# A change to a kernel

A Trainium2 kernel in raw Bass. Each change is traced through the code before it is run; then its result is given, and at the end why.

## The inputs

From the reference program:

~~~python
D_MODEL = 2048
BATCH = 1
SEQ = 256
DEPTH = 2
CHUNK = 64
D_MIX = D_MODEL
N_MIXERS = 4
GROUP_W = D_MIX // N_MIXERS
LRU_HEADS = 4
LRU_BLOCK = GROUP_W // LRU_HEADS
LRU_CONV = 4
LRU_C = 8.0
SCONV_W = 3
GLA_HEADS = 4
GLA_DK = GROUP_W // (2 * GLA_HEADS)
GLA_DV = GROUP_W // GLA_HEADS
GLA_RANK = 16
GLA_TAU = 16.0
ATT_HEADS = 4
ATT_HD = GROUP_W // ATT_HEADS
ATT_PREV_CHUNKS = 8
ATT_BAND = ATT_PREV_CHUNKS + 1
REL_CLIP = 256
N_GROUPS = 4
EXPERTS_PER_GROUP = 4
N_EXPERTS = N_GROUPS * EXPERTS_PER_GROUP
TOP_K = 2
D_EXPERT = D_MODEL // 4
LN_EPS = 1e-5
RMS_EPS = 1e-6
DN_ALPHA = (2 * DEPTH) ** 0.25
DN_BETA = (8 * DEPTH) ** -0.25
IN_SPLITS = (GROUP_W, GROUP_W,
             GROUP_W, GROUP_W, GROUP_W,
             GLA_HEADS * GLA_DK, GLA_HEADS * GLA_DK, GROUP_W, GROUP_W, GLA_RANK,
             GROUP_W, GROUP_W, GROUP_W)
D_IN = sum(IN_SPLITS)
SPLIT_POINTS = tuple(int(p) for p in np.cumsum(IN_SPLITS)[:-1])
~~~

The reference program's inputs, by name, type and shape:

~~~text
x: float32 [1, 256, 2048]
ln0_g: float32 [2048]
ln0_b: float32 [2048]
w_in: float32 [2, 2048, 5648]
conv_a_w: float32 [2, 4, 512]
conv_a_b: float32 [2, 512]
lru_wa: float32 [2, 4, 128, 128]
lru_ba: float32 [2, 512]
lru_wx: float32 [2, 4, 128, 128]
lru_bx: float32 [2, 512]
lru_lam: float32 [2, 512]
conv_b_w: float32 [2, 3, 512]
gla_wa2: float32 [2, 16, 256]
gla_ba2: float32 [2, 256]
gla_norm_w: float32 [2, 512]
att_rel_bias: float32 [2, 4, 513]
w_out: float32 [2, 2048, 2048]
ln1_g: float32 [2, 2048]
ln1_b: float32 [2, 2048]
w_rg: float32 [2, 2048, 4]
b_rg: float32 [2, 4]
w_re: float32 [2, 2048, 16]
b_re: float32 [2, 16]
w_gate: float32 [2, 16, 2048, 512]
w_up: float32 [2, 16, 2048, 512]
w_down: float32 [2, 16, 512, 2048]
ln2_g: float32 [2, 2048]
ln2_b: float32 [2, 2048]
~~~

## The kernel

This version passes the check below. Parts that the changes do not touch are left out, as marked.

~~~python
from contextlib import ExitStack
import numpy as np
import concourse.bass as bass
from concourse import mybir
F32 = mybir.dt.float32
I32 = mybir.dt.int32
U32 = mybir.dt.uint32
ALU = mybir.AluOpType
ACT = mybir.ActivationFunctionType
AX = mybir.AxisListType
P = 128
BLK = 64
# ... lines 13 to 19 left out
C_A = 4096
RANK = 16
ROWS = {"conv_a_w": (0, 16), "conv_a_b": (16, 4), "lru_ba": (20, 4), "lru_bx": (24, 4), "lru_lam": (28, 4),
        "conv_b_w": (32, 12), "gla_ba2": (44, 2), "gla_norm_w": (46, 4)}
NROWS = 50
class Signal:
    def __init__(self, sem, per_layer):
        self.sem, self.per_layer = sem, per_layer
    def at(self, layer, k):
        return layer * self.per_layer + k
def trunk(nc, x, ln0_g, ln0_b, w_in, conv_a_w, conv_a_b, lru_wa, lru_ba, lru_wx, lru_bx, lru_lam, conv_b_w,
          gla_wa2, gla_ba2, gla_norm_w, att_rel_bias, w_out, ln1_g, ln1_b, w_rg, b_rg, w_re, b_re,
          w_gate, w_up, w_down, ln2_g, ln2_b, out):
    _, T, D = x.shape
    L, E = w_gate.shape[0], w_gate.shape[1]
    F = w_gate.shape[3]
    KD = D // P
    KF = F // P
    NT = T // P
    CH = 64
    NC = T // CH
    HEADS = 4
    G = w_rg.shape[2]
    NR = G + E
# ... lines 44 to 52 left out
    LRU_C, TAU = 8.0, 16.0
    ctx = ExitStack()
    with ctx:
        def sb(name, shape, dt=F32):
            return ctx.enter_context(nc.sbuf_tensor(name, shape, dt))
        def semaphore(name):
            return ctx.enter_context(nc.semaphore(name))
        def signal(name, per_layer):
            return Signal(semaphore(name), per_layer)
# ... lines 62 to 64 left out
        def area(kib, words):
            return arena[:, kib * KB:kib * KB + words]
        def unit(kib):
            return area(kib, 1024)
        def blocks(ap, n):
            return ap.rearrange("p (b t) -> p b t", b=n)
        hT = area(0, KD * T).rearrange("p (k t) -> p k t", k=KD)
        mixT = area(16, KD * T).rearrange("p (k t) -> p k t", k=KD)
        a_qT, a_kT, a_v, a_H = unit(32), unit(36), unit(40), unit(44)
        a_P = blocks(area(48, HEADS * 384), HEADS)
        a_PT = blocks(area(54, HEADS * 384), HEADS)
# ... lines 76 to 84 stand in the diff
        c_sq, c_rs = unit(44), unit(48)
        r_x, r_g, r_u, r_r, r_i = unit(52), unit(56), unit(60), unit(40), unit(76)
# ... lines 87 to 93 stand in the diff
        hot = area(36, 2 * S).rearrange("p (t s) -> p t s", t=NT)
        hotw = area(40, 2 * S).rearrange("p (t s) -> p t s", t=NT)
        xe = area(72, KD * BLK).rearrange("p (k s) -> p k s", k=KD)
        hmid, sgate = area(76, 256), area(77, 256)
# ... lines 98 to 104 stand in the diff
        lo_row, hi_row = sb("lo_row", [1, P]), sb("hi_row", [1, P])
        par = sb("par", [P, L, NROWS])
        cs, csn = sb("cs", [P, L, 4]), sb("csn", [P, L, 4])
        cur, cur_cs = sb("cur", [P, NROWS]), sb("cur_cs", [P, 2, 4])
# ... lines 109 to 115 stand in the diff
        stats = sb("stats", [P, NT, 4, 6])
        mv = sb("mv", [P, NT, 2])
        rstd = sb("rstd", [P, NT, 2])
        nmax, rsum = sb("nmax", [P, 2, HEADS]), sb("rsum", [P, 2, HEADS])
        blast = sb("blast", [P, 8])
        def small(at, shape):
            n = int(np.prod(shape))
            ap = arena[:, 48 * KB + at:48 * KB + at + n]
            if len(shape) == 2:
                return ap.rearrange("p (a b) -> p a b", b=shape[1])
            return ap.rearrange("p (a b c) -> p a b c", b=shape[1], c=shape[2])
        lg = small(0, (NT, NR))
# ... lines 128 to 136 left out
        carry = sb("carry", [P, 1])
        tabi = sb("tabi", [P, 4, 16], I32)
        ps = ctx.enter_context(nc.psum_tensor("ps", [P, 8, 512], F32))
        def banks(b, n):
            return ps[:, b:b + n, :].rearrange("p b n -> p (b n)")
        def slab(slot):
            return ring[:, slot, :].rearrange("p (k n) -> p k n", k=KD)
        def slab_down(slot):
# ... lines 145 to 152 stand in the diff
        gb1_loaded, gb2_loaded = signal("gb1_loaded", 32), signal("gb2_loaded", 32)
        stored = semaphore("stored")
        consts = semaphore("consts")
        par_T, par_ready = semaphore("par_T"), semaphore("par_ready")
        sp_in, sp_exp, cs_ready = semaphore("sp_in"), semaphore("sp_exp"), semaphore("cs_ready")
        var_ready, std_ready, xn_ready = (semaphore(n) for n in ("var_ready", "std_ready", "xn_ready"))
        xnT_done, hT_act, hT_dve = (semaphore(n) for n in ("xnT_done", "hT_act", "hT_dve"))
        h_ready = semaphore("h_ready")
        acc_full = signal("acc_full", 2 * (N_IN + N_OUT))
        z_evac = signal("z_evac", 2 * (N_IN - 1))
        res_add = signal("res_add", 2 * N_OUT)
        att_scores, att_max, att_exp, att_prob = (signal(n, 1) for n in ("att_scores", "att_max", "att_exp", "att_prob"))
        att_pT, att_pTs, att_o, att_done = (signal(n, 1) for n in ("att_pT", "att_pTs", "att_o", "att_done"))
        ca_done, ca_evac, la_done, la_abs, la_ln, bc_ready = (
            signal(n, 1) for n in ("ca_done", "ca_evac", "la_done", "la_abs", "la_ln", "bc_ready"))
        exps_ready, qk_ready, bl_ready, dec_ready = (signal(n, 1) for n in ("exps_ready", "qk_ready", "bl_ready", "dec_ready"))
        ke_T, ke_evac, gsc_done, gsc_evac = (signal(n, 1) for n in ("ke_T", "ke_evac", "gsc_done", "gsc_evac"))
        kv_done, state_ready, go_done, sq_ready, ms_done, ms_sqrt, gla_done = (
            signal(n, 1) for n in ("kv_done", "state_ready", "go_done", "sq_ready", "ms_done", "ms_sqrt", "gla_done"))
        u_ready, gates_done, sig_ready, at_ready, om_ready, mult_ready, lru_done, gates_free = (
# ... lines 173 to 178 stand in the diff
        cur_ready = semaphore("cur_ready")
        gath_done = signal("gath_done", KD)
        gath_act, gath_dve = signal("gath_act", KD // 2), signal("gath_dve", KD // 2)
        xe_ready, gu_done, sg_ready, hm_ready, hmT_done, hmT_ready, y_done, yraw_ready, yt_done, y_evac = (
            semaphore(n) for n in ("xe_ready", "gu_done", "sg_ready", "hm_ready", "hmT_done", "hmT_ready", "y_done",
                                   "yraw_ready", "yt_done", "y_evac"))
        yS_done = signal("yS_done", 16)
        yS_act, yS_dve = signal("yS_act", 8), signal("yS_dve", 8)
        sc_done, ffn_add = signal("sc_done", 2 * N_OUT), signal("ffn_add", 2 * N_OUT)
        block = ctx.enter_context(nc.Block())
        def expert_row(eng, row, e):
            hi = {0: S, 1: T // BLK, 2: 4096}[row]
            return eng.value_load(tabi[0:1, row, bass.ds(e, 1)], min_val=1 if row == 1 else 0, max_val=hi)
        def bank_order(head):
            return (head % 2) * 2 + head // 2
        def block_start(first, j):
            return nc.s_assert_within(first + j * BLK, 0, S, skip_runtime_bounds_check_because=
                                      "a block starts at or before its expert's last slot")
        @block.sync
        def _(sp_eng):
            eng = sp_eng
            def load(l, slab_index, slot, halves):
# ... lines 201 to 207 stand in the diff
                    eng.wait_ge(half_used, l * (2 * (FIRST_E + 3 * E)) + max(2 * s + 2, 4))
                    for i in (1, 0):
                        eng.dma_start(slab(s % SLOTS)[:, 8 * i:8 * i + 8, :], src[:, 8 * i:8 * i + 8, :]
                                      ).then_inc(slab_loaded[s % SLOTS][i], 16)
                for c in range(N_OUT):
                    s = N_IN + c
                    src = w_out[bass.ds(l, 1), :, c * 512:c * 512 + 512].rearrange("o (k p) n -> p (o k) n", p=P)
                    load(l, s, s % SLOTS, [(slab(s % SLOTS)[:, 8 * i:8 * i + 8, :], lambda i=i: src[:, 8 * i:8 * i + 8, :])
                                           for i in range(2)])
                with eng.Fori(0, E) as e:
                    eng.wait_ge(half_used, l * (2 * (FIRST_E + 3 * E)) + 2 * (FIRST_E + 3 * e + 1) + 2)
                    for i in range(2):
                        for m, w in enumerate((w_gate, w_up)):
                            src = w.rearrange("l e d f -> (l e) d f")[bass.ds(l * E + e, 1)].rearrange(
                                "o (p k) n -> p (o k) n", k=KD)
                            eng.dma_start(slab(m)[:, 8 * i:8 * i + 8, :], src[:, 8 * i:8 * i + 8, :]
                                          ).then_inc(slab_loaded[m][i], 16)
                    src = w_down.rearrange("l e f d -> (l e) f d")[bass.ds(l * E + e, 1)].rearrange(
# ... lines 226 to 234 stand in the diff
                eng.memset(t[:], 0.0)
            eng.memset(causal[:], 1.0)
# ... lines 237 to 241 left out
            eng.affine_select(out=ident[:], in_=ident[:], compare_op=ALU.not_equal, fill=1.0, base=0,
                              pattern=[[-1, P]], channel_multiplier=1)
            eng.affine_select(out=anti[:], in_=anti[:], compare_op=ALU.not_equal, fill=1.0, base=-(P - 1),
                              pattern=[[1, P]], channel_multiplier=1)
            eng.affine_select(out=before[:], in_=before[:], compare_op=ALU.is_ge, fill=1.0, base=0,
                              pattern=[[-1, P]], channel_multiplier=1)
            eng.affine_select(out=causal[:], in_=causal[:], compare_op=ALU.is_ge, fill=0.0, base=0,
                              pattern=[[1, P]], channel_multiplier=-1)
            eng.iota(slot_iota[:], pattern=[[1, S]], base=0, channel_multiplier=0,
                     allow_small_or_imprecise_dtypes=True)
            eng.iota(desc[:], pattern=[[-1, 4]], base=4, channel_multiplier=0,
                     allow_small_or_imprecise_dtypes=True)
# ... lines 254 to 281 stand in the diff
            for c in range(0, 8, 2):
                eng.wait_ge(xnT_done, (2 * l + 1 + second) * 8 + c + 1)
                for k in (2 * c, 2 * c + 1):
                    last = eng.activation(hT[:, k, :], ps[:, c, (k % 2) * T:(k % 2) * T + T], ACT.Identity,
                                          bias=cur_ln[:, second, 1, k:k + 1],
                                          scale=cur_ln[:, second, 0, k:k + 1])
# ... lines 288 to 293 stand in the diff
                    eng.dma_start(par_rows[l * NROWS + r0:l * NROWS + r0 + n, :],
                                  ap[l].rearrange("k (b c) -> (k b) c", c=P)).then_inc(par_loaded, 16)
                for name, ap in (("conv_a_b", conv_a_b), ("lru_ba", lru_ba), ("lru_bx", lru_bx), ("lru_lam", lru_lam),
                                 ("gla_ba2", gla_ba2), ("gla_norm_w", gla_norm_w)):
# ... lines 298 to 334 stand in the diff
                def evacuate(s, func=ACT.Copy, scale=1.0):
                    d = dest[W_IN[s][0]]
                    for i in range(2):
                        eng.wait_ge(acc_full.sem, acc_full.at(l, 2 * s + i + 1))
                        eng.activation(d[:, i * 512:i * 512 + 512], ps[:, i, :], func, scale=scale
                                       ).then_inc(z_evac.sem, 1)
                evacuate(0, scale=float(P) ** -0.5)
# ... lines 342 to 345 left out
                for hd in range(HEADS):
                    eng.activation(a_P[:, hd, 0:P], ps[:, 2 + hd, 0:P], ACT.Exp, bias=nmax[:, 0, hd:hd + 1],
                                   accum_out=rsum[:, 0, hd:hd + 1])
                    last = eng.activation(a_P[:, hd, P:384], ps[:, 2 + hd, P:384], ACT.Exp, bias=nmax[:, 1, hd:hd + 1],
                                          accum_out=rsum[:, 1, hd:hd + 1])
                last.then_inc(att_exp.sem, 1)
                evacuate(4)
# ... lines 353 to 359 stand in the diff
                               ).then_inc(att_done.sem, 1)
                eng.wait_ge(la_abs.sem, la_abs.at(l, 1))
                eng.activation(c_t1, c_t1, ACT.Exp)
                eng.drain()
                eng.activation(c_t1, c_t1, ACT.Ln, bias=1.0).then_inc(la_ln.sem, 1)
                eng.wait_ge(bc_ready.sem, bc_ready.at(l, 1))
                eng.activation(c_qd, c_bcum, ACT.Exp, scale=1.0 / TAU)
                eng.activation(c_ki, c_bcum, ACT.Exp, scale=-1.0 / TAU)
                eng.activation(c_ke, c_t1, ACT.Exp, scale=1.0 / TAU)
                eng.activation(blast[:], c_bcum.rearrange("p (n c) -> p n c", c=CH)[:, :, CH - 1], ACT.Exp,
                               scale=1.0 / TAU).then_inc(exps_ready.sem, 1)
                evacuate(6)
                eng.wait_ge(ke_T.sem, ke_T.at(l, 1))
                eng.activation(c_keT.rearrange("p t c -> p (t c)"), ps[:, 3, :], ACT.Copy).then_inc(ke_evac.sem, 1)
# ... lines 374 to 382 left out
                eng.activation(c_rs, c_rs, ACT.Sqrt).then_inc(ms_sqrt.sem, 1)
# ... lines 384 to 394 left out
                for b in range(4):
                    eng.activation(r_t[:, b * T:b * T + T], r_r[:, b * T:b * T + T], ACT.Tanh,
                                   scale=cur_cs[:, 0, b:b + 1])
                eng.drain()
                for b in range(4):
                    last = eng.activation(r_r[:, b * T:b * T + T], r_r[:, b * T:b * T + T], ACT.Exp,
                                          scale=cur_cs[:, 1, b:b + 1])
                last.then_inc(at_ready.sem, 1)
                evacuate(9)
                eng.wait_ge(om_ready.sem, om_ready.at(l, 1))
                eng.activation(r_t, r_t, ACT.Sqrt).then_inc(mult_ready.sem, 1)
# ... lines 406 to 412 stand in the diff
                              ).then_inc(router_loaded.sem, 16)
# ... lines 414 to 419 stand in the diff
                    eng.wait_ge(gath_done.sem, gath_done.at(l, k + 1))
                    eng.activation(xgT[:, k, 0:S], ps[:, k % 8, :], ACT.Identity,
# ... lines 422 to 428 stand in the diff
                    with eng.Fori(0, n) as j:
                        eng.wait_ge(gu_done, g0 + j + 2)
                        eng.activation(sgate, ps[:, 0, 0:256], ACT.Silu).then_inc(sg_ready, 1)
                        eng.wait_ge(hmT_done, g0 + j + 1)
                        eng.activation(hmT.rearrange("p q n -> p (q n)"), ps[:, 1, 0:256], ACT.Copy
                                       ).then_inc(hmT_ready, 1)
# ... lines 435 to 440 stand in the diff
                            last = eng.activation(dst[:, c, :, :, bass.ds(block_start(first, j), BLK)], src[:, c], ACT.Copy)
                        last.then_inc(y_evac, 1)
                for c in range(0, 16, 2):
                    eng.wait_ge(yS_done.sem, yS_done.at(l, c + 1))
                    eng.activation(ySort[:, c // 4, (c % 4) * 512:(c % 4) * 512 + 512], ps[:, c % 8, :], ACT.Copy
# ... lines 446 to 452 stand in the diff
            def turn(n):
                eng.wait_ge(xn_ready, (n + 1) * NT)
                for c in range(8):
                    for k in (2 * c, 2 * c + 1):
                        for t in range(NT):
# ... lines 458 to 471 stand in the diff
                n_load = l * PER_SLOT + s // SLOTS + 1
                eng.wait_ge(slab_loaded[slot][0], 16 * n_load)
                eng.wait_ge(slab_loaded[slot][1], 16 * n_load)
                for i in range(2):
                    if s >= 1:
                        eng.wait_ge(z_evac.sem, z_evac.at(l, 2 * (s - 1) + i + 1))
                    if token_major:
                        for k in range(KD):
                            last = eng.matmul(ps[:, i, :], hT[:, k, i * P:i * P + P], w[:, k, :],
                                              start=(k == 0), stop=(k == KD - 1))
                    else:
                        for b in (2 * i, 2 * i + 1):
                            for k in range(KD):
                                last = eng.matmul(ps[:, i, (b % 2) * T:(b % 2) * T + T], w[:, k, b * P:b * P + P],
                                                  hT[:, k, :], start=(k == 0), stop=(k == KD - 1))
                    last.then_inc(acc_full.sem, 1)
# ... lines 488 to 501 stand in the diff
                        for sbk in range(t + 1):
                            o = ps[:, 2 + hd, (t + sbk) * P:(t + sbk) * P + P]
# ... lines 504 to 512 left out
                for hd in range(HEADS):
                    for c in range(3):
# ... lines 515 to 521 stand in the diff
                eng.wait_ge(att_pTs.sem, att_pTs.at(l, 1))
                eng.wait_ge(ca_evac.sem, ca_evac.at(l, 1))
                eng.wait_ge(z_evac.sem, z_evac.at(l, 6))
                v = blocks(a_v, NT)
                for hd in range(HEADS):
# ... lines 527 to 530 left out
                for b in range(2):
                    last = eng.matmul(ps[:, 2, b * T:b * T + T], c_wa2[:, b * P:b * P + P], c_aT, start=True, stop=True)
# ... lines 533 to 599 left out
                for c in range(N_OUT):
# ... lines 601 to 604 left out
                    for t in range(NT):
# ... lines 606 to 609 left out
                        for i, k in enumerate(order):
                            last = eng.matmul(ps[:, t, :], mixT[:, k, t * P:t * P + P], slab(s % SLOTS)[:, k, :],
                                              start=(i == 0), stop=(i == KD - 1))
                        last.then_inc(acc_full.sem, 1)
                    release()
                turn(2 * l + 1)
# ... lines 616 to 625 stand in the diff
                eng.matmul(ps[:, 1, 16:32], ones[:], M[:, 2, 0, :], start=True, stop=False)
                eng.matmul(ps[:, 1, 16:32], before[:], M[:, 2, 1, :], start=False, stop=True)
# ... lines 628 to 630 left out
                for k in range(KD):
                    if k >= 8:
                        if k % 2 == 0:
                            eng.wait_ge(gath_act.sem, gath_act.at(l, (k - 8) // 2 + 1))
                        else:
                            eng.wait_ge(gath_dve.sem, gath_dve.at(l, (k - 8) // 2 + 1))
                    for t in range(NT):
                        last = eng.matmul(ps[:, k % 8, :], h[:, t, k:D:KD], hot[:, t, :], start=(t == 0), stop=(t == NT - 1))
                    last.then_inc(gath_done.sem, 1)
                eng.wait_ge(gath_act.sem, gath_act.at(l, 8))
                eng.wait_ge(gath_dve.sem, gath_dve.at(l, 8))
# ... lines 642 to 646 left out
                def expert_block(g, e, last_block):
                    n_load = l * PER_SLOT + FIRST_E // SLOTS + e + 1
                    eng.wait_ge(xe_ready, g + 1)
                    for i in range(2):
# ... lines 651 to 657 left out
                        if i == 1:
                            last.then_inc(gu_done, 1)
# ... lines 660 to 678 left out
                    eng.wait_ge(y_evac, g + 1)
# ... lines 680 to 682 left out
                with eng.Fori(0, E) as e:
                    n, g0 = expert_row(eng, 1, e), expert_row(eng, 2, e)
# ... lines 685 to 688 left out
                n, g0 = expert_row(eng, 1, E - 1), expert_row(eng, 2, E - 1)
                eng.wait_ge(y_evac, g0 + n + 1)
# ... lines 691 to 709 left out
                turn(2 * l + 2)
        @block.vector
        def _(eng):
            def tt(o, a, b, op):
# ... lines 714 to 723 stand in the diff
                eng.drain()
                ts(rstd[:, :, 1], mv[:, :, 1], LN_EPS, None, ALU.add).then_inc(var_ready, 1)
                eng.wait_ge(std_ready, n + 1)
                eng.reciprocal(rstd[:, :, 1], rstd[:, :, 0])
# ... lines 728 to 743 stand in the diff
            ts(s0, lam, -1.0, 0.0, ALU.mult, ALU.max)
            eng.scalar_tensor_tensor(s1, lam, -1.0, lam, ALU.mult, ALU.min).then_inc(sp_in, 1)
            eng.wait_ge(sp_exp, 1)
            ts(s2, s1, 2.0, None, ALU.add)
# ... lines 748 to 750 left out
            tt(s1, s1, s2, ALU.mult)
            eng.drain()
            tt(s2, s1, s1, ALU.mult)
            eng.drain()
            ts(s3, s2, 1.0 / 17.0, 1.0 / 15.0, ALU.mult, ALU.add)
            for d in (13.0, 11.0, 9.0, 7.0, 5.0, 3.0, 1.0):
                eng.drain()
                tt(s3, s3, s2, ALU.mult)
                eng.drain()
                ts(s3, s3, 1.0 / d, None, ALU.add)
            eng.drain()
            tt(s3, s3, s1, ALU.mult)
            eng.drain()
            eng.scalar_tensor_tensor(s3, s3, 2.0, s0, ALU.mult, ALU.add)
# ... lines 765 to 774 stand in the diff
                eng.tensor_copy(cur_cs[:, 1, :], csn[:, bass.ds(l, 1), :].rearrange("p o r -> p (o r)"))
                eng.tensor_copy(cur_ln[:], lnc[:, bass.ds(2 * l + 1, 2), :, :]).then_inc(cur_ready, 1)
                eng.wait_ge(att_scores.sem, att_scores.at(l, 1))
                eng.tensor_reduce(nmax[:, 0, :], ps[:, 2:6, 0:P], AX.X, ALU.max, negate=True)
                eng.tensor_reduce(nmax[:, 1, :], ps[:, 2:6, P:384], AX.X, ALU.max, negate=True).then_inc(att_max.sem, 1)
# ... lines 780 to 782 left out
                for hd in range(HEADS):
# ... lines 784 to 794 left out
                for i in range(8):
                    sl = slice(i * CH, i * CH + CH)
# ... lines 797 to 804 left out
                tt(c_ke, c_ke, c_qk[:, 512:1024], ALU.mult).then_inc(qk_ready.sem, 1)
# ... lines 806 to 826 left out
                for n in range(3):
                    bank = (6, 7, 2)[n]
                    for b in range(2):
                        for i in range(2):
                            r = slice(64 * i, 64 * i + 64)
                            src = ps[r, bank, b * 256 + i * P:b * 256 + i * P + P]
# ... lines 833 to 863 left out
                for d in range(1, 3):
                    eng.drain()
                    for b in range(4):
                        eng.scalar_tensor_tensor(cv[:, b, d:T], pp[:, b, 0:T - d], column(l, "conv_b_w", (2 - d) * 4 + b),
                                                 cv[:, b, d:T], ALU.mult, ALU.add)
                eng.wait_ge(mult_ready.sem, mult_ready.at(l, 1))
                tt(r_i, r_i, r_t, ALU.mult)
                eng.drain()
# ... lines 872 to 877 stand in the diff
                    eng.wait_ge(acc_full.sem, acc_full.at(l, 21 + i))
                    tt(mixT[:, 4 + 2 * i:6 + 2 * i, :].rearrange("p k t -> p (k t)"), b_cv[:, i * 512:i * 512 + 512],
                       ps[:, i, :], ALU.mult).then_inc(mixb_ready.sem, 1)
                eng.wait_ge(h_ready, (2 * l + 1) * NT)
                for c in range(N_OUT):
                    for t in range(NT):
# ... lines 884 to 894 stand in the diff
                    eng.tensor_reduce(top, vals, AX.X, ALU.max)
                    eng.drain()
                    tt(rk, vals, top.to_broadcast([P, NT, 4]), ALU.is_equal)
                    eng.drain()
                    tt(rk, rk, desc[:].rearrange("p (o n) -> p o n", o=1).to_broadcast([P, NT, 4]), ALU.mult)
                    eng.drain()
                    eng.tensor_reduce(rkm, rk, AX.X, ALU.max)
                    eng.drain()
                    tt(dst, rk, rkm.to_broadcast([P, NT, 4]), ALU.is_equal)
# ... lines 904 to 916 left out
                tt(ex[:, :, 4:5], emax[:, 1], emax[:, 0], ALU.subtract).then_inc(ex_in.sem, 1)
# ... lines 918 to 921 left out
                tt(M[:, 2], M[:, 0], M[:, 1], ALU.add).then_inc(m_ready.sem, 1)
# ... lines 923 to 947 left out
                eng.tensor_copy(tabi[:, 0:3, :], tab).then_inc(tab_ready.sem, 1)
# ... lines 949 to 963 left out
                eng.memset(xgT[:, :, S:SP_], 0.0)
                ht = area(46, 512)
                for t in range(NT):
# ... lines 967 to 969 left out
                    tt(hotw[:, t, :], hotw[:, t, :], ht, ALU.add)
                    eng.drain()
                for k in range(1, KD, 2):
# ... lines 973 to 981 stand in the diff
                    eng.wait_ge(yS_done.sem, yS_done.at(l, c + 1))
                    eng.tensor_copy(ySort[:, c // 4, (c % 4) * 512:(c % 4) * 512 + 512], ps[:, c % 8, :]
                                    ).then_inc(yS_dve.sem, 1)
                eng.wait_ge(h_ready, (2 * l + 2) * NT)
                for c in range(N_OUT):
                    for t in range(NT):
# ... lines 988 to 995 stand in the diff
        'w_re', 'b_re', 'w_gate', 'w_up', 'w_down', 'ln2_g', 'ln2_b']
# ... lines 997 to 1011 left out
~~~

## The check

Each version is built for the chip and then run in the instruction-level simulator with its race detector on. The run must end, and the outputs must be finite and agree with the reference within bounds. A version can fail by a data race, a semaphore race, a deadlock, NaN or inf, wrong values, a read of memory that it has not written, or a refusal by the build. The simulator fills memory that was never written with NaN and refuses most reads of bytes that still belong to an earlier tile.

## Change 1, to the kernel above

~~~diff
--- before.py
+++ after.py
@@ -76,9 +76,8 @@
         c_qk, c_v, c_g = unit(60), unit(64), unit(68)
         c_bcum, c_t1 = area(72, 512), area(74, 512)
         c_qd, c_ki, c_ke = area(76, 512), area(78, 512), area(80, 512)
-        c_aT = area(82, T)[0:RANK, :]
-        c_wa2 = area(83, 256)[0:RANK, :]
-        c_wca = area(84, KD * RANK).rearrange("p (k r) -> p k r", k=KD)
+        c_aT, c_wa2 = area(82, T), area(83, 256)
+        c_wca = area(84, KD * 32).rearrange("p (k r) -> p k r", k=KD)
         c_keT = area(86, 512).rearrange("p (t c) -> p t c", t=NT)
         c_scT = blocks(unit(32), 8)
         c_state = area(36, 3 * 256).rearrange("p (n b v) -> p n b v", n=3, b=2)
@@ -87,7 +86,6 @@
         r_w = area(80, 1024).rearrange("p (m h j) -> p m h j", m=2, h=HEADS)
         r_t = unit(32)
         b_c, b_h, b_cv, b_p = unit(64), unit(68), unit(72), unit(36)
-        gb1 = area(72, 2 * D).rearrange("p (m n) -> p m n", m=2)
         xgT = area(0, KD * SP_).rearrange("p (k s) -> p k s", k=KD)
         yT = area(36, KD * SP_).rearrange("p (k s) -> p k s", k=KD)
         ySort = area(0, 4 * D).rearrange("p (b n) -> p b n", b=4)
@@ -98,7 +96,7 @@
         hmT = area(82, 2 * P).rearrange("p (q n) -> p q n", q=2)
         yraw = area(83, 1024)
         pw = area(78, 4 * T).rearrange("p (b t) -> p b t", b=4)
-        gb2 = area(56, 2 * D).rearrange("p (m n) -> p m n", m=2)
+        gb = area(56, 2 * D).rearrange("p (m n) -> p m n", m=2)
         par_rows = area(32, P)
         ident, ones, before, anti = sb("ident", [P, P]), sb("ones", [P, P]), sb("before", [P, P]), sb("anti", [P, P])
         causal = sb("causal", [P, P])
@@ -109,7 +107,9 @@
         cur_ln = sb("cur_ln", [P, 2, 2, KD])
         sp = sb("sp", [P, 4, L * 4])
         lnc = sb("lnc", [P, 1 + 2 * L, 2, KD])
-        wr = area(52, KD * NR).rearrange("p (k n) -> p k n", k=KD)
+        wr = area(52, KD * 32).rearrange("p (k n) -> p k n", k=KD)
+        lgp = area(44, T)
+        fold = sb("fold", [P, 32])
         br = area(54, NR)
         desc = sb("desc", [P, 4])
         slot_iota = sb("slot_iota", [P, S], mybir.dt.int16)
@@ -145,8 +145,10 @@
             return ring[:, slot, :].rearrange("p (k n) -> p k n", k=KF)
         slab_loaded = [[semaphore(f"slab_loaded_{s}{i}") for i in range(2)] for s in range(SLOTS)]
         half_used = semaphore("half_used")
-        x_loaded, par_loaded, lnc_loaded = semaphore("x_loaded"), semaphore("par_loaded"), semaphore("lnc_loaded")
-        small_loaded = signal("small_loaded", 16 * 3)
+        x_loaded = [semaphore(f"x_loaded_{t}") for t in range(NT)]
+        par_loaded, lnc_loaded, lnc0_loaded = semaphore("par_loaded"), semaphore("lnc_loaded"), semaphore("lnc0_loaded")
+        small_loaded = signal("small_loaded", 16 * 6)
+        pads_ready = semaphore("pads_ready")
         router_loaded = signal("router_loaded", 16 * 4)
         lru_loaded = signal("lru_loaded", 16 * 2)
         gb0_loaded = semaphore("gb0_loaded")
@@ -173,6 +175,8 @@
             signal(n, 1) for n in ("u_ready", "gates_done", "sig_ready", "at_ready", "om_ready", "mult_ready",
                                    "lru_done", "gates_free"))
         mixb_ready = signal("mixb_ready", 2)
+        lgp_done, lgp_ready = signal("lgp_done", 1), signal("lgp_ready", 1)
+        fold_ready = semaphore("fold_ready")
         logits_done, ex_in, ex_ready, m_ready, ranks_done, tab_ready, hot_ready = (
             signal(n, 1) for n in ("logits_done", "ex_in", "ex_ready", "m_ready", "ranks_done", "tab_ready", "hot_ready"))
         pwT_done, pw_ready = (signal(n, 1) for n in ("pwT_done", "pw_ready"))
@@ -201,7 +205,8 @@
                 eng.wait_ge(half_used, l * (2 * (FIRST_E + 3 * E)) + (2 * slab_index + 2))
                 for i, (dst, src) in enumerate(halves):
                     eng.dma_start(dst, src()).then_inc(slab_loaded[slot][i], 16)
-            eng.dma_start(h[:], x[0].rearrange("(t p) n -> p t n", p=P)).then_inc(x_loaded, 16)
+            for t in range(NT):
+                eng.dma_start(h[:, t, :], x[0, t * P:t * P + P, :]).then_inc(x_loaded[t], 16)
             with eng.Fori(0, L) as l:
                 for s, (_, c0) in enumerate(W_IN):
                     src = w_in[bass.ds(l, 1), :, c0:c0 + 512].rearrange("o (p k) n -> p (o k) n", k=KD)
@@ -226,9 +231,10 @@
                         "o (k p) n -> p (o k) n", p=P)
                     load(l, FIRST_E + 3 * e + 2, 2, [(slab_down(2)[:, 2 * i:2 * i + 2, :], lambda i=i: src[:, 2 * i:2 * i + 2, :])
                                                      for i in range(2)])
-            eng.wait_ge(h_ready, NT * (1 + 2 * L))
-            eng.dma_start(out[0].rearrange("(t p) n -> p t n", p=P), h[:]).then_inc(stored, 16)
-            eng.wait_ge(stored, 16)
+            for t in range(NT):
+                eng.wait_ge(h_ready, NT * 2 * L + t + 1)
+                eng.dma_start(out[0, t * P:t * P + P, :], h[:, t, :]).then_inc(stored, 16)
+            eng.wait_ge(stored, 16 * NT)
         @block.gpsimd
         def _(eng):
             for t in (ident, before, anti, lo_row, hi_row):
@@ -254,28 +260,14 @@
             eng.drain()
             eng.affine_select(out=causal[:, CH:P], in_=causal[:, CH:P], compare_op=ALU.is_ge, fill=0.0, base=-CH,
                               pattern=[[0, CH]], channel_multiplier=1).then_inc(consts, 1)
-            def affine_h(gb_loaded, gb_value, gb, read_done, read_value, before_last=()):
-                eng.wait_ge(gb_loaded, gb_value)
-                eng.wait_ge(read_done, read_value)
+            with eng.Fori(0, L) as l:
+                eng.wait_ge(gb1_loaded.sem, gb1_loaded.at(l, 32))
+                eng.wait_ge(gath_done.sem, gath_done.at(l, KD))
                 for t in range(NT):
                     eng.tensor_tensor(h[:, t, :], h[:, t, :], gb[:, 0, :], ALU.mult)
                 eng.drain()
-                for sem, value in before_last:
-                    eng.wait_ge(sem, value)
                 for t in range(NT):
                     eng.tensor_tensor(h[:, t, :], h[:, t, :], gb[:, 1, :], ALU.add).then_inc(h_ready, 1)
-            affine_h(gb0_loaded, 32, gb2, xnT_done, 8)
-            with eng.Fori(0, L) as l:
-                affine_h(gb1_loaded.sem, gb1_loaded.at(l, 32), gb1, gath_done.sem, gath_done.at(l, KD),
-                         ((gath_act.sem, gath_act.at(l, KD // 2)), (gath_dve.sem, gath_dve.at(l, KD // 2)),
-                          (tab_ready.sem, tab_ready.at(l, 1))))
-                eng.drain()
-                with eng.Fori(0, E) as e:
-                    first, n, g0 = expert_row(eng, 0, e), expert_row(eng, 1, e), expert_row(eng, 2, e)
-                    with eng.Fori(0, n) as j:
-                        eng.wait_ge(gu_done, g0 + j + 1)
-                        eng.tensor_copy(xe, xgT[:, :, bass.ds(block_start(first, j), BLK)]).then_inc(xe_ready, 1)
-                affine_h(gb2_loaded.sem, gb2_loaded.at(l, 32), gb2, xnT_done, (2 * l + 3) * 8)
         def norm_T_dyn(eng, l, second):
             eng.wait_ge(var_ready, 2 * l + 2 + second)
             eng.activation(rstd[:, :, 0], rstd[:, :, 1], ACT.Sqrt).then_inc(std_ready, 1)
@@ -288,6 +280,20 @@
                 last.then_inc(hT_act, 1)
         @block.scalar
         def _(eng):
+            for m, v in enumerate((ln0_g, ln0_b)):
+                eng.dma_start(lnc[:, 0, m, :], v.rearrange("(p k) -> p k", k=KD)).then_inc(lnc0_loaded, 16)
+            for m, v in enumerate((ln0_g, ln0_b)):
+                eng.dma_start(gb[:, m, :], v.rearrange("(o n) -> o n", o=1).to_broadcast([P, D])).then_inc(gb0_loaded, 16)
+            eng.drain().then_inc(y_evac, 1)
+            eng.wait_ge(var_ready, 1)
+            eng.activation(rstd[:, :, 0], rstd[:, :, 1], ACT.Sqrt).then_inc(std_ready, 1)
+            eng.wait_ge(lnc0_loaded, 32)
+            for c in range(0, 8, 2):
+                eng.wait_ge(xnT_done, c + 1)
+                for k in (2 * c, 2 * c + 1):
+                    last = eng.activation(hT[:, k, :], ps[:, c, (k % 2) * T:(k % 2) * T + T], ACT.Identity,
+                                          bias=lnc[:, 0, 1, k:k + 1], scale=lnc[:, 0, 0, k:k + 1])
+                last.then_inc(hT_act, 1)
             for l in range(L):
                 for name, ap in (("conv_a_w", conv_a_w), ("conv_b_w", conv_b_w)):
                     r0, n = ROWS[name]
@@ -298,37 +304,25 @@
                     r0, n = ROWS[name]
                     eng.dma_start(par_rows[l * NROWS + r0:l * NROWS + r0 + n, :],
                                   ap[l].rearrange("(b c) -> b c", c=P)).then_inc(par_loaded, 16)
-            vectors = [(ln0_g, ln0_b)]
+            vectors = []
             for l in range(L):
                 vectors += [(ln1_g[l], ln1_b[l]), (ln2_g[l], ln2_b[l])]
             for n, pair in enumerate(vectors):
                 for m, v in enumerate(pair):
-                    eng.dma_start(lnc[:, n, m, :], v.rearrange("(p k) -> p k", k=KD)).then_inc(lnc_loaded, 16)
-            for m, v in enumerate((ln0_g, ln0_b)):
-                eng.dma_start(gb2[:, m, :], v.rearrange("(o n) -> o n", o=1).to_broadcast([P, D])).then_inc(gb0_loaded, 16)
-            eng.drain().then_inc(y_evac, 1)
+                    eng.dma_start(lnc[:, n + 1, m, :], v.rearrange("(p k) -> p k", k=KD)).then_inc(lnc_loaded, 16)
             eng.wait_ge(sp_in, 1)
             eng.activation(sp[:, 1, :], sp[:, 1, :], ACT.Exp).then_inc(sp_exp, 1)
-            def norm_T(n, which, base):
-                eng.wait_ge(var_ready, base + 1)
-                eng.activation(rstd[:, :, 0], rstd[:, :, 1], ACT.Sqrt).then_inc(std_ready, 1)
-                for c in range(0, 8, 2):
-                    eng.wait_ge(xnT_done, base * 8 + c + 1)
-                    for k in (2 * c, 2 * c + 1):
-                        last = eng.activation(hT[:, k, :], ps[:, c, (k % 2) * T:(k % 2) * T + T], ACT.Identity,
-                                              bias=lnc[:, which, 1, k:k + 1], scale=lnc[:, which, 0, k:k + 1])
-                    last.then_inc(hT_act, 1)
-            eng.wait_ge(lnc_loaded, 16 * 2 * (1 + 2 * L))
-            norm_T(0, 0, 0)
             with eng.Fori(0, L) as l:
                 eng.wait_ge(h_ready, (2 * l + 1) * NT)
-                for m in range(1):
-                    rb = att_rel_bias[bass.ds(l, 1)]
-                    src = bass.AP(tensor=rb.tensor, offset=rb.offset + P + 1,
-                                  ap=[[1, P], [att_rel_bias.shape[2], HEADS], [1, T]])
-                    eng.dma_start(blocks(a_H, HEADS), src).then_inc(small_loaded.sem, 16)
-                eng.dma_start(c_wa2, gla_wa2[bass.ds(l, 1)].rearrange("o r c -> (o r) c")).then_inc(small_loaded.sem, 16)
-                eng.dma_start(c_wca, w_in[bass.ds(l, 1), :, C_A:C_A + RANK].rearrange("o (p k) n -> p (o k) n", k=KD)
+                rb = att_rel_bias[bass.ds(l, 1)]
+                src = bass.AP(tensor=rb.tensor, offset=rb.offset + P + 1,
+                              ap=[[1, P], [att_rel_bias.shape[2], HEADS], [1, T]])
+                eng.dma_start(blocks(a_H, HEADS), src).then_inc(small_loaded.sem, 16)
+                eng.wait_ge(pads_ready, l + 1)
+                for c in range(4):
+                    eng.dma_start(c_wa2[32 * c:32 * c + RANK, :], gla_wa2[bass.ds(l, 1)].rearrange("o r c -> (o r) c")
+                                  ).then_inc(small_loaded.sem, 16)
+                eng.dma_start(c_wca[:, :, 0:RANK], w_in[bass.ds(l, 1), :, C_A:C_A + RANK].rearrange("o (p k) n -> p (o k) n", k=KD)
                               ).then_inc(small_loaded.sem, 16)
                 dest = {"dq": a_qT, "dk": a_kT, "dv": a_v, "cqk": c_qk, "cv": c_v, "cg": c_g, "ax": r_x, "ag": r_g,
                         "bc": b_c, "bh": b_h}
@@ -353,7 +347,7 @@
                 eng.wait_ge(att_pT.sem, att_pT.at(l, 1))
                 eng.activation(a_PT, ps[:, 2:6, 0:384], ACT.Copy).then_inc(att_pTs.sem, 1)
                 eng.wait_ge(ca_done.sem, ca_done.at(l, 1))
-                eng.activation(c_aT, ps[0:RANK, 6, 0:T], ACT.Copy).then_inc(ca_evac.sem, 1)
+                eng.activation(c_aT, ps[:, 6, 0:T], ACT.Copy).then_inc(ca_evac.sem, 1)
                 evacuate(5, ACT.Silu)
                 eng.wait_ge(att_o.sem, att_o.at(l, 1))
                 eng.activation(mixT[:, 12:16, :].rearrange("p k t -> p (k t)"), banks(6, 2), ACT.Copy
@@ -406,7 +400,7 @@
                 eng.wait_ge(mixb_ready.sem, mixb_ready.at(l, 2))
                 eng.wait_ge(lru_done.sem, lru_done.at(l, 1))
                 for m, v in enumerate((ln1_g, ln1_b)):
-                    eng.dma_start(gb1[:, m, :], v[bass.ds(l, 1)].to_broadcast([P, D])).then_inc(gb1_loaded.sem, 16)
+                    eng.dma_start(gb[:, m, :], v[bass.ds(l, 1)].to_broadcast([P, D])).then_inc(gb1_loaded.sem, 16)
                 eng.dma_start(wr[:, :, 0:G], w_rg[bass.ds(l, 1)].rearrange("o (p k) g -> p (o k) g", k=KD)
                               ).then_inc(router_loaded.sem, 16)
                 eng.dma_start(wr[:, :, G:NR], w_re[bass.ds(l, 1)].rearrange("o (p k) g -> p (o k) g", k=KD)
@@ -414,6 +408,8 @@
                 eng.dma_start(br[:, 0:G], b_rg[bass.ds(l, 1)].to_broadcast([P, G])).then_inc(router_loaded.sem, 16)
                 eng.dma_start(br[:, G:NR], b_re[bass.ds(l, 1)].to_broadcast([P, E])).then_inc(router_loaded.sem, 16)
                 norm_T_dyn(eng, l, 0)
+                eng.wait_ge(lgp_done.sem, lgp_done.at(l, 1))
+                eng.activation(lgp, ps[:, 0, 0:T], ACT.Copy).then_inc(lgp_ready.sem, 1)
                 eng.wait_ge(ex_in.sem, ex_in.at(l, 1))
                 eng.activation(ex, ex, ACT.Exp).then_inc(ex_ready.sem, 1)
                 for k in range(0, KD, 2):
@@ -422,7 +418,6 @@
                                    bias=cur_ln[:, 0, 1, k:k + 1], scale=cur_ln[:, 0, 0, k:k + 1]
                                    ).then_inc(gath_act.sem, 1)
                 eng.wait_ge(pwT_done.sem, pwT_done.at(l, 1))
-                eng.wait_ge(h_ready, (2 * l + 2) * NT)
                 eng.activation(pw.rearrange("p b t -> p (b t)"), banks(6, 2), ACT.Copy).then_inc(pw_ready.sem, 1)
                 with eng.Fori(0, E) as e:
                     first, n, g0 = expert_row(eng, 0, e), expert_row(eng, 1, e), expert_row(eng, 2, e)
@@ -435,6 +430,7 @@
                         eng.wait_ge(y_done, g0 + j + 1)
                         eng.activation(yraw, banks(2, 2), ACT.Copy).then_inc(yraw_ready, 1)
                         eng.wait_ge(yt_done, g0 + j + 1)
+                        eng.wait_ge(h_ready, (2 * l + 2) * NT)
                         dst = yT.rearrange("p (i c q) s -> p c i q s", i=2, c=2)
                         src = banks(4, 2).rearrange("p (i q c s) -> p c i q s", i=2, q=4, c=2)
                         for c in range(2):
@@ -446,7 +442,7 @@
                                    ).then_inc(yS_act.sem, 1)
                 eng.wait_ge(yS_done.sem, yS_done.at(l, 16))
                 for m, v in enumerate((ln2_g, ln2_b)):
-                    eng.dma_start(gb2[:, m, :], v[bass.ds(l, 1)].to_broadcast([P, D])).then_inc(gb2_loaded.sem, 16)
+                    eng.dma_start(gb[:, m, :], v[bass.ds(l, 1)].to_broadcast([P, D])).then_inc(gb2_loaded.sem, 16)
                 norm_T_dyn(eng, l, 1)
         @block.tensor
         def _(eng):
@@ -458,14 +454,10 @@
                             o = (k % 2) * T + t * P
                             last = eng.transpose(ps[:, c, o:o + P], h[:, t, k:D:KD], ident[:])
                     last.then_inc(xnT_done, 1)
-            eng.wait_ge(consts, 1)
-            eng.wait_ge(par_loaded, 16 * 8 * L)
-            eng.transpose(ps[:, 0, 0:L * NROWS], par_rows[0:L * NROWS, :], ident[0:L * NROWS, 0:L * NROWS]
-                          ).then_inc(par_T, 1)
-            eng.wait_ge(par_ready, 1)
-            turn(0)
             eng.drain().then_inc(half_used, HALVES)
             eng.drain().then_inc(gu_done, 1)
+            eng.wait_ge(consts, 1)
+            turn(0)
             def project(l, s, token_major):
                 slot = s % SLOTS
                 w = slab(slot)
@@ -488,14 +480,20 @@
                 return last
             def release():
                 eng.drain().then_inc(half_used, 2)
+            eng.wait_ge(hT_act, 4)
+            eng.wait_ge(hT_dve, 4)
+            eng.wait_ge(par_loaded, 16 * 8 * L)
+            eng.transpose(ps[:, 2, 0:L * NROWS], par_rows[0:L * NROWS, :], ident[0:L * NROWS, 0:L * NROWS]
+                          ).then_inc(par_T, 1)
             with eng.Fori(0, L) as l:
                 eng.wait_ge(hT_act, (2 * l + 1) * 4)
                 eng.wait_ge(hT_dve, (2 * l + 1) * 4)
                 for s in range(4):
                     project(l, s, W_IN[s][0] == "dv")
                     release()
+                eng.wait_ge(small_loaded.sem, small_loaded.at(l, 96))
                 eng.wait_ge(z_evac.sem, z_evac.at(l, 4))
-                eng.wait_ge(small_loaded.sem, small_loaded.at(l, 48))
+                eng.wait_ge(par_ready, 1)
                 qT, kT, band = blocks(a_qT, 4), blocks(a_kT, 4), blocks(a_H, 4)
                 for hd in range(HEADS):
                     for t in range(NT):
@@ -515,7 +513,9 @@
                         last = eng.transpose(ps[:, 2 + hd, c * P:c * P + P], a_P[:, hd, c * P:c * P + P], ident[:])
                 last.then_inc(att_pT.sem, 1)
                 for k in range(KD):
-                    last = eng.matmul(ps[0:RANK, 6, 0:T], c_wca[:, k, :], hT[:, k, :], start=(k == 0), stop=(k == KD - 1))
+                    c = 32 * (k % 4)
+                    last = eng.matmul(ps[c:c + 32, 6, 0:T], c_wca[:, k, :], hT[:, k, :], start=(k < 4), stop=(k >= KD - 4),
+                                      tile_position=(0, c))
                 last.then_inc(ca_done.sem, 1)
                 project(l, 5, False)
                 release()
@@ -616,10 +616,16 @@
                 eng.wait_ge(router_loaded.sem, router_loaded.at(l, 64))
                 eng.wait_ge(hT_act, (2 * l + 2) * 4)
                 eng.wait_ge(hT_dve, (2 * l + 2) * 4)
+                for k in range(KD):
+                    c = 32 * (k % 4)
+                    last = eng.matmul(ps[c:c + 32, 0, 0:T], wr[:, k, :], hT[:, k, :], start=(k < 4), stop=(k >= KD - 4),
+                                      tile_position=(0, c))
+                last.then_inc(lgp_done.sem, 1)
+                eng.wait_ge(lgp_ready.sem, lgp_ready.at(l, 1))
+                eng.wait_ge(fold_ready, 1)
                 for t in range(NT):
-                    for k in range(KD):
-                        last = eng.matmul(ps[:, 0, t * NR:t * NR + NR], hT[:, k, t * P:t * P + P], wr[:, k, :],
-                                          start=(k == 0), stop=(k == KD - 1))
+                    last = eng.matmul(ps[:, 2, t * NR:t * NR + NR], lgp[:, t * P:t * P + P], fold[:, 0:NR],
+                                      start=True, stop=True)
                 last.then_inc(logits_done.sem, 1)
                 eng.wait_ge(m_ready.sem, m_ready.at(l, 1))
                 eng.matmul(ps[:, 1, 0:16], before[:], M[:, 2, 0, :], start=True, stop=True)
@@ -714,10 +720,7 @@
                 return eng.tensor_tensor(o, a, b, op)
             def ts(o, a, s1, s2, op0, op1=None):
                 return eng.tensor_scalar(o, a, s1, s2, op0, op1) if op1 is not None else eng.tensor_scalar(o, a, s1, None, op0)
-            def norm(n, gb):
-                for t in range(NT):
-                    for c in range(4):
-                        eng.bn_stats(stats[:, t, c, :], h[:, t, c * 512:c * 512 + 512])
+            def norm(n, gb, vectors_there=None):
                 eng.drain()
                 for t in range(NT):
                     eng.bn_aggr(mv[:, t, :], stats[:, t, :, :].rearrange("p c s -> p (c s)"))
@@ -728,16 +731,30 @@
                 eng.drain()
                 for t in range(NT):
                     ts(h[:, t, :], h[:, t, :], mv[:, t, 0:1], rstd[:, t, 1:2], ALU.subtract, ALU.mult).then_inc(xn_ready, 1)
+                if vectors_there:
+                    eng.wait_ge(*vectors_there)
                 for c in range(1, 8, 2):
                     eng.wait_ge(xnT_done, n * 8 + c + 1)
                     for k in (2 * c, 2 * c + 1):
                         g_, b_ = gb[:, 0, k:k + 1], gb[:, 1, k:k + 1]
                         last = ts(hT[:, k, :], ps[:, c, (k % 2) * T:(k % 2) * T + T], g_, b_, ALU.mult, ALU.add)
                     last.then_inc(hT_dve, 1)
+            def affine_h(gb_loaded, value):
+                eng.wait_ge(gb_loaded, value)
+                for t in range(NT):
+                    tt(h[:, t, :], h[:, t, :], gb[:, 0, :], ALU.mult)
+                    eng.drain()
+                    tt(h[:, t, :], h[:, t, :], gb[:, 1, :], ALU.add).then_inc(h_ready, 1)
             def column(l, name, i):
                 return cur[:, ROWS[name][0] + i:ROWS[name][0] + i + 1]
+            for t in range(NT):
+                eng.wait_ge(x_loaded[t], 16)
+                for c in range(4):
+                    eng.bn_stats(stats[:, t, c, :], h[:, t, c * 512:c * 512 + 512])
+            norm(0, lnc[:, 0], (lnc0_loaded, 32))
+            affine_h(gb0_loaded, 32)
             eng.wait_ge(par_T, 1)
-            eng.tensor_copy(par[:].rearrange("p l r -> p (l r)"), ps[:, 0, 0:L * NROWS]).then_inc(par_ready, 1)
+            eng.tensor_copy(par[:].rearrange("p l r -> p (l r)"), ps[:, 2, 0:L * NROWS]).then_inc(par_ready, 1)
             eng.drain()
             lam = par[:, :, ROWS["lru_lam"][0]:ROWS["lru_lam"][0] + 4]
             s0, s1, s2, s3 = (sp[:, i, :].rearrange("p (l b) -> p l b", l=L) for i in range(4))
@@ -765,10 +782,12 @@
             eng.drain()
             ts(cs[:], s3, LRU_C, None, ALU.mult)
             ts(csn[:], s3, -LRU_C, None, ALU.mult).then_inc(cs_ready, 1)
-            eng.wait_ge(x_loaded, 16)
-            eng.wait_ge(lnc_loaded, 16 * 2 * (1 + 2 * L))
-            norm(0, lnc[:, 0])
+            eng.wait_ge(consts, 1)
+            eng.tensor_reduce(fold[:], ident[:].rearrange("p (c n) -> p n c", c=4), AX.X, ALU.add).then_inc(fold_ready, 1)
+            eng.wait_ge(lnc_loaded, 16 * 4 * L)
             with eng.Fori(0, L) as l:
+                eng.memset(c_wa2, 0.0)
+                eng.memset(c_wca[:, :, RANK:32], 0.0).then_inc(pads_ready, 1)
                 eng.wait_ge(hT_act, (2 * l + 1) * 4)
                 eng.tensor_copy(cur[:], par[:, bass.ds(l, 1), :].rearrange("p o r -> p (o r)"))
                 eng.tensor_copy(cur_cs[:, 0, :], cs[:, bass.ds(l, 1), :].rearrange("p o r -> p (o r)"))
@@ -872,6 +891,7 @@
                 for b in range(4):
                     sl = slice(b * T, b * T + T)
                     eng.tensor_tensor_scan(r_u[:, sl], r_r[:, sl], r_i[:, sl], 0.0, ALU.mult, ALU.add)
+                eng.memset(wr[:, :, NR:32], 0.0)
                 eng.drain()
                 tt(mixT[:, 0:4, :].rearrange("p k t -> p (k t)"), r_u, r_g, ALU.mult).then_inc(lru_done.sem, 1)
                 for i in range(2):
@@ -884,11 +904,12 @@
                         eng.wait_ge(acc_full.sem, acc_full.at(l, 2 * (N_IN + c) + t + 1))
                         sl = h[:, t, c * 512:c * 512 + 512]
                         eng.scalar_tensor_tensor(sl, sl, ALPHA, ps[:, t, :], ALU.mult, ALU.add).then_inc(res_add.sem, 1)
-                eng.drain()
+                        eng.drain()
+                        eng.bn_stats(stats[:, t, c, :], sl)
                 norm(2 * l + 1, cur_ln[:, 0])
                 eng.wait_ge(router_loaded.sem, router_loaded.at(l, 64))
                 eng.wait_ge(logits_done.sem, logits_done.at(l, 1))
-                tt(lg, ps[:, 0, 0:NT * NR].rearrange("p (t n) -> p t n", t=NT),
+                tt(lg, ps[:, 2, 0:NT * NR].rearrange("p (t n) -> p t n", t=NT),
                    br.rearrange("p (o n) -> p o n", o=1).to_broadcast([P, NT, NR]), ALU.add)
                 eng.drain()
                 def first_of(dst, vals, top):
@@ -973,9 +994,14 @@
                     eng.wait_ge(gath_done.sem, gath_done.at(l, k + 1))
                     ts(xgT[:, k, 0:S], ps[:, k % 8, :], cur_ln[:, 0, 0, k:k + 1],
                        cur_ln[:, 0, 1, k:k + 1], ALU.mult, ALU.add).then_inc(gath_dve.sem, 1)
+                eng.drain()
                 with eng.Fori(0, E) as e:
-                    n, g0 = expert_row(eng, 1, e), expert_row(eng, 2, e)
+                    first, n, g0 = expert_row(eng, 0, e), expert_row(eng, 1, e), expert_row(eng, 2, e)
                     with eng.Fori(0, n) as j:
+                        eng.wait_ge(gu_done, g0 + j + 1)
+                        eng.wait_ge(gath_act.sem, gath_act.at(l, KD // 2))
+                        eng.tensor_scalar(xe, xgT[:, :, bass.ds(block_start(first, j), BLK)], 1.0, None, ALU.mult
+                                          ).then_inc(xe_ready, 1)
                         eng.wait_ge(sg_ready, g0 + j + 1)
                         tt(hmid, sgate, ps[:, 0, 256:512], ALU.mult).then_inc(hm_ready, 1)
                 for c in range(1, 16, 2):
@@ -988,8 +1014,10 @@
                         eng.wait_ge(sc_done.sem, sc_done.at(l, 2 * c + t + 1))
                         sl = h[:, t, c * 512:c * 512 + 512]
                         eng.scalar_tensor_tensor(sl, sl, ALPHA, ps[:, 2 * c + t, :], ALU.mult, ALU.add)
-                eng.drain()
+                        eng.drain()
+                        eng.bn_stats(stats[:, t, c, :], sl)
                 norm(2 * l + 2, cur_ln[:, 1])
+                affine_h(gb2_loaded.sem, gb2_loaded.at(l, 32))
                 eng.drain()
 _INS = ['x', 'ln0_g', 'ln0_b', 'w_in', 'conv_a_w', 'conv_a_b', 'lru_wa', 'lru_ba', 'lru_wx', 'lru_bx', 'lru_lam',
         'conv_b_w', 'gla_wa2', 'gla_ba2', 'gla_norm_w', 'att_rel_bias', 'w_out', 'ln1_g', 'ln1_b', 'w_rg', 'b_rg',
~~~

### Trace

1. The diff, in order.
 - `c_aT`, `c_wa2` take 128 partitions; `c_wca` grows to KD*32.
 - `gb1` at 72 and `gb2` at 56 become one `gb` at 56.
 - `wr` is padded to 32 columns; `lgp` (44 KiB) and `fold` are new.
 - Semaphores: `x_loaded` per tile, `lnc0_loaded`, `small_loaded` 96 per layer, `pads_ready`, `lgp_done`, `lgp_ready`, `fold_ready`.
 - Sync: x and out move per tile.
 - GpSimd: only the middle affine stays; the xe copy and the other two affines leave.
 - Scalar: first norm inlined; lnc split; four `c_wa2` copies; `lgp` copy; h_ready wait moved from pw to the yT write.
 - Tensor: `par_T` moves after turn(0) into bank 2; ca and router matmuls are column-tiled; fold matmul to bank 2.
 - Vector: bn_stats in the residual loops, `affine_h`, fold, pad memsets, xe copy.

2. Space. `c_wca` has 16*32 = 512 words, 2 KiB, 84..86, and `c_keT` starts at 86. `wr` covers 52..54 and `br` starts at 54. `gb` has 4096 words, 56..72, and `xe` starts at 72. `lgp` covers 44..45, while `hotw` ends by 44 at S = 512 and `ht` starts at 46. No new neighbour is touched.

3. Does h_ready still count correctly? Vector's first `affine_h` gives 2. In layer 0 GpSimd gives 4 and Vector gives 6; in layer 1, 8 and 10. The waits are (2l+1)*2 = 2, 6; (2l+2)*2 = 4, 8; and out waits 2*2*2+t+1 = 9, 10. GpSimd's increments follow gath_done, and Vector's second residual waits for them before its own affine, so the two writers of this semaphore alternate in a fixed order.

4. Startup, searched for a cycle. Vector waits `x_loaded[t]`, normalises, and waits lnc0_loaded 32 (two DMAs). Scalar issues those DMAs first, takes var_ready 1, then hT. PE does turn(0), waits hT_act 4 and hT_dve 4, then par_loaded, which Scalar issues after its norm. Vector does `affine_h(gb0_loaded, 32)`, then waits par_T. Scalar waits sp_in only after issuing everything. lnc_loaded: 4 DMAs per layer, 16*4*L. No edge points back.

5. Bank 2 in the par transpose: turn(0)'s c = 2 is emptied by Scalar, covered by hT_act 4. Vector reads bank 2 while PE may already project, but project writes banks 0 and 1. The first later write to bank 2, the scores, follows `eng.wait_ge(par_ready, 1)`. No conflict of bank.

6. Vector's affine writes h. Does PE still transpose it? norm's last odd c is 7, waiting n*8+8: 8, 24, 40. All eight groups are read. Within the affine, mult, drain, add for each t. The residual loop also drains before bn_stats, and norm begins with a drain before bn_aggr.

7. Pads. Vector zeroes `c_wa2` and columns 16..31 of `c_wca`, and the second memset raises pads_ready to l+1. Scalar starts the `a_H` DMA, waits it, then starts 4+1 more DMAs: 96. PE waits `small_loaded.at(l, 96)`. Could the memset strike layer l-1's `yraw` (83..87)? Its last PE read precedes sc_done, which Vector waited. At l = 0 nothing lived there.

8. Column tiles of ca: k = 0..3 start at partitions 0, 32, 64, 96; k = 4..11 accumulate; k = 12..15 stop. The Trainium skill's PSUM page says first_mm clears the bank only over the written 32-partition quadrants, so four open groups in bank 6 keep their bits. All use row tile 0 over K = 128 and different column tiles, which the same page allows in one bank. The output start partition equals the tile's column. Rows 32c..32c+15 hold partial sums and 16..31 of each group are 0. `c_wa2` repeats the 16 rows at 32c with zero pads, so K = 128 sums the four parts. Every partition read is written. Does the attention output overwrite bank 6 early? PE waits ca_evac.

9. Router. The memset of `wr[:, :, 20:32]` follows the scan, when the printed lines show no further use of `r_x` (52..56); lru_done, after a drain, leads to Scalar's DMAs. The tiled sums land in bank 0 rows 32c+n. `fold` reduces `ident` viewed p n c over c = 4: fold[p,n] = 1 where p mod 32 = n. Then lgp^T·fold gives [token, n], and columns 0:20 are taken. Bank 2 was emptied at hT_act (2l+2)*4. Two start=True matmuls use disjoint columns and neither accumulates later. Gathers into banks 0 and 2 follow m_ready, which Vector gives after reading the logits. Values differ only by summation order.

10. `gb` at 56..72 against r_g, r_u, b_c, b_h: Scalar loads after mixb_ready 2 and lru_done, and Vector has read all of them. Against yT, whose rows reach 72 if SP_ is 576: the first yT write now follows h_ready (2l+2)*NT, so GpSimd has read gb1. The ln2 load follows yS_done 16 and that same wait, which runs since each expert has at least one block. Layer l+1's `c_qk` at 60 follows h_ready (2l+3)*NT, after Vector's gb2 read. Is pw safe without its old wait? It is at 78..82, where `gb1` no longer lies.

11. GpSimd's middle affine: does anyone still read h? gath_done 16 comes after every gather and, because matmuls complete in order, after the transposes. The dropped before_last waits guarded xgT and tabi, which GpSimd no longer reads.

12. xe on Vector. Block 0: gu_done g0+1 is the initial 1; gath_act 8 covers Scalar's even k, and the new drain covers Vector's odd k and the S:SP_ memset. xe_ready 1; PE gives gu_done 2; Scalar sgate; Vector hmid; then block 1 waits gu_done 2, so old xe reads are over. A middle block g repeats this. Could PE need xe g+1 before taking hm g? Vector makes hm g from gu_done and sg_ready alone, then xe g+1, so either order advances. Scalar's sg for g+1 needs it to finish g, including h_ready, which GpSimd gives without the experts. The last block leaves ySort (0..32) to be written after yS_done, after the last xgT read via xe_ready. PE's inner expert lines 660-678 are left out, so the exact overlap there is not checked.

13. Operands: the memsets, tensor_reduce, and tensor_scalar read and write SBUF on Vector; Scalar reads PSUM for `lgp` over all 128 partitions; GpSimd touches only SBUF. Vector now also loads row 0 of `tabi`, which it wrote earlier with waits and drains between.

14. Weighing: no step left an open fault. The riskiest new access is the yT write over the shared `gb`, closed by `eng.wait_ge(h_ready, (2 * l + 2) * NT)` before it; next is the four-group accumulation in one bank, closed by the quadrant rule. The forecast is a pass, with the left-out expert and table lines as the remaining doubt.

Verdict before the run: it passes the check (chance of passing: 82 in 100).

### Result

The version failed with a data race.

~~~text
RaceCondition: Single-core race (core 0)
READ(cs) without proper synchronization with prior op WRITE(cs) which is DVE instruction #51, but this READ is only synchronized with DVE instructions through #50.
Prior Instruction I-2533 : DVE TensorScalarPtr out=[dt.float32@cs_set:[[8, 128], [1, 8]]] in=[dt.float32@sp_set+24:[[32, 128], [1, 8]], 8] op0=AluOpType.mult reverse0=False op1=AluOpType.bypass reverse1=False apply_transpose=False is_tensor_scalar_addr=False is_scalar_tensor_tensor=False is_tensor_tensor_scan=False negate_second_output=False 
Current Instruction I-2559 : DVE TensorCopy out=[dt.float32@cur_cs_set:[[8, 128], [1, 4]]] in=[dt.float32@cs_set:R[DVE_tmp_2564][[8, 128], [1, 4]]] 
~~~

## Trying a fix

Vector reads its own result too early. DVE #51, I-2533, is `ts(cs[:], s3, LRU_C, None, ALU.mult)`. The read, I-2559, is the copy of `cs` into `cur_cs[:, 0, :]` in the layer loop. The last drain stands before #51, so the read is synchronized only through #50. Before the change, `norm(0, lnc[:, 0])` stood between them, with drains and waits that covered both tables. The change moved it ahead of the parameter work. The fold reduction and the waits on `consts`, `lnc_loaded` and `hT_act` do not order the read after #51. `csn`, written next and copied next, has the same gap. A repair has to complete both writes before the copies that read them. One drain before `Fori` does so once; a wait for `cs_ready` would also serve, but the drain includes the fold reduction.

~~~diff
--- before.py
+++ after.py
@@ -785,4 +785,5 @@
             eng.wait_ge(consts, 1)
             eng.tensor_reduce(fold[:], ident[:].rearrange("p (c n) -> p n c", c=4), AX.X, ALU.add).then_inc(fold_ready, 1)
+            eng.drain()
             eng.wait_ge(lnc_loaded, 16 * 4 * L)
             with eng.Fori(0, L) as l:
~~~

The drain completes the writes of `cs`, `csn` and `fold` before either layer copies the tables. It adds no semaphore count and no space, and it waits only for Vector work whose inputs are already there, so it closes no cycle. The affine in front of this code already ran without a report. The remaining risk is a second fault further on, in the column tiles, the shared `gb` or the xe copies, which the first report hid. Chance of passing: 77 in 100.

The patched version passed the check.

The run confirms that one `eng.drain()` before the loop closes the reported race and that the check finds no second fault behind it; the patched version was not run on a chip. `csn` and `fold` had no report of their own, so their share is not tested alone. The patch cures the fault and keeps the change whole.

## Why change 1 failed

The checker's rule, from the message, is that Vector program order alone does not order a write before a read. The drains in the old `norm` protected both tables. The Trainium skill's VectorE page also calls same-engine read-after-write unsafe, but measured that one intervening Vector instruction removes the stale read. Five intervene here, so a chip would likely read correctly.

The trace in hindsight. Step 4 listed the startup order and searched it only for a cycle. It jumped from the par transpose to the `lnc_loaded` count and never paired the `cs` and `csn` writes with their first reads. Step 1 noted that Scalar's first norm was inlined, but its Vector line does not say that `norm(0, lnc[:, 0])` moved ahead of the parameter work. Step 7 looked at the memsets at the loop head only for the `pads_ready` handshake and for memory reuse.

What was assumed is that moving the norm changes only timing. The diff removes the call from the lines between `ts(csn[:], s3, -LRU_C, None, ALU.mult).then_inc(cs_ready, 1)` and the loop, and puts no drain in its place. The kernel's habit of draining between dependent Vector instructions, as all through the `s3` chain, pointed to the pair.

Step 14's claim that no step left an open fault therefore rested on a pair never examined. The accesses it ranked as riskiest, the yT write over the shared `gb` and the four-group accumulation, stand unaltered in the patched version, which passed.

To carry over. When a block that contains drains or semaphore waits is moved on one engine's queue, list the writes before its old place and their first reads after it, and find for each pair a drain or semaphore wait that still orders them.
